# A change to a kernel

A Trainium2 kernel in raw Bass. Each change is traced through the code before it is run; then its result is given, and at the end why.

## The inputs

From the reference program:

~~~python
D_MODEL = 1024
BATCH = 1
SEQ = 512
DEPTH = 1
D_MIX = D_MODEL
SB_HEAD_DIM = 64
D_SB = D_MIX // 2
SB_HEADS = D_SB // SB_HEAD_DIM
BLOCK_Q = 128
D_LRU = D_MIX // 4
LRU_BLOCKS = 4
LRU_BLOCK = D_LRU // LRU_BLOCKS
LRU_CONV_WIDTH = 4
LRU_C = 8.0
D_CONF = D_MIX // 4
CONF_CONV_WIDTH = 31
D_IN = 3 * D_SB + 2 * D_LRU + 2 * D_CONF
N_GROUPS = 4
EXPERTS_PER_GROUP = 8
N_EXPERTS = N_GROUPS * EXPERTS_PER_GROUP
TOP_K_FINE = 2
D_EXPERT = D_MODEL // 2
MOE_BLOCK = 256
EPS = 1e-6
CTX_LEN = 256
GRID_W = 64
MIX_W = D_MODEL
F_W = MIX_W // 2
F_GROUPS = 4
F_GROUP_W = F_W // F_GROUPS
DN_W = MIX_W - F_W
DN_HEADS = 4
DK = DN_W // DN_HEADS
DV = DN_W // DN_HEADS
QK_W = DN_HEADS * DK
V_W = DN_HEADS * DV
CONV_CH = 2 * QK_W + V_W
W_IN = F_W + CONV_CH + V_W + 4 * DN_HEADS
CONV_K = 3
CHUNK = 64
N_EXPERTS_2 = N_GROUPS * EXPERTS_PER_GROUP
TOP_K = 2
D_EXPERT_2 = D_MODEL // 2
MOE_BLOCK_2 = 128
_drawn_inputs = setup_inputs
def setup_inputs(seed=0):
    out = dict(first_inputs(seed))
    for name, value in second_inputs(seed + 1).items():
        if name != "x":
            out[name + "_2"] = value
    return out
def setup_inputs(seed=0):
    import zlib
    import numpy as np
    out = dict(_drawn_inputs(seed))
    spreads = {}
    factors = {'lru_ba': 8.0,
     'lru_bx': 6.032,
     'conf_ln_b': 3.786,
     'conf_pw_b': 2.976,
     'ctx_2': 8.0,
     'c_ctx_2': 8.0,
     'b_mod_2': 6.599,
     'norm1_g_2': 8.0,
     'onorm_g_2': 8.0,
     'norm2_g_2': 8.0,
     'b_group_2': 8.0,
     'b_router_2': 8.0,
     'final_g_2': 2.84}
    for name, (base, spread) in spreads.items():
        noise = np.random.default_rng([zlib.crc32(name.encode()), seed]).standard_normal(out[name].shape)
        drawn = base * np.exp(spread * noise) if base else spread * noise
        out[name] = jnp.asarray(drawn.astype(out[name].dtype))
    for name, factor in factors.items():
        out[name] = (out[name] * factor).astype(out[name].dtype)
    return out
~~~

## The kernel

This version passes the check below. Parts that the changes do not touch are left out, as marked.

~~~python
from contextlib import ExitStack
import concourse.bass as bass
from concourse import mybir
ALU = mybir.AluOpType
ACT = mybir.ActivationFunctionType
F32 = mybir.dt.float32
I32 = mybir.dt.int32
U32 = mybir.dt.uint32
AX = mybir.AxisListType.X
P = 128
T = 512
D = 1024
KD = D // P
TT = T // P
HD = 64
# ... lines 16 to 30 left out
RANK = [next(_rest) if r is None else r for r in RANK]
# ... lines 32 to 35 left out
LASTB = [{p: n for n, (p, _) in enumerate(b)} for b in BLOCKS]
FIRSTB = [{p: n for n, (p, _) in reversed(list(enumerate(b)))} for b in BLOCKS]
# ... lines 38 to 49 left out
PARAMS = [
    ("g1", KD), ("gq", 1), ("gk", 1), ("lcw", 2 * CW), ("lcb", 2), ("lba", 2), ("lbx", 2), ("lam", 2),
# ... lines 52 to 63 left out
MATS = ["ident", "ones", "lt", "le", "ge", "gtd", "ltd", "gtl", "ltl", "blk", "nge", "nones", "blk16"]
# ... lines 65 to 77 left out
def build(nc, a, out):
    with ExitStack() as ctx:
# ... lines 80 to 82 left out
        def S(name):
            if name not in sems:
                sems[name] = ctx.enter_context(nc.semaphore(name))
            return sems[name]
# ... lines 87 to 91 left out
        mats = sb("mats", [P, len(MATS), P])
        rw = sb("rw", [P, 2, KD, NR])
        gw = sb("gw", [P, KD, 16])
        smallf = sb("smallf", [P, 740])
        smalli = sb("smalli", [P, 144 + NOV + 1 + NE], I32)
        psum = [ctx.enter_context(nc.psum_tensor(f"bank{i}", [P, 512], F32)) for i in range(8)]
        modd = dram("modd", (2, 6 * D))
        xnd = [dram(f"xnd{m}", (T, D)) for m in range(2)]
        yd = [dram(f"yd{m}", (2 * T, D)) for m in range(2)]
        x2d = dram("x2d", (T, D))
        diag = dram("diag", (2, 16, 8, 16, 16))
        M = {n: mats[:, i, :] for i, n in enumerate(MATS)}
        def pcol(name, j=0, w=1):
            c = PCOL[name][0] + j
            return par[:, c:c + w]
# ... lines 107 to 119 left out
        eps, one, gq8, lam8, lamt = small(1), small(1), small(1), small(2), small(4)
        ssq, rstd, cs = small(4), small(4), small(2 * KD)
        mAn, mBn, mAp, mBp = small(KD), small(KD), small(KD), small(KD)
        aX, aC = small(KD), small(KD)
        mc = chunks(small(8 * KD), KD)
        MC = ["x0", "x1", "x3", "x4", "x3p", "x4p", "c0", "c1"]
# ... lines 126 to 147 left out
        for n, u in enumerate(U_MOD):
            plain[u] = cols(a["w_mod"], n)
        for n, u in enumerate(U_IN):
# ... lines 151 to 155 left out
        second = [cols(a["w_in_2"], n) for n in (2, 1, 3, 0, 4)]
        second += [a["dft"].rearrange("(c p) n -> p c n", p=P)]
        U_K, U_Q, U_V, U_FX, U_Z, U_DFT = range(U_F, U_F + 6)
        second += [None, None, None] + [cols(a["w_out_2"], n) for n in range(2)]
        U_TILES, U_OUT2 = U_F + 6, U_F + 9
        for n, v in enumerate(second):
            plain[U_F + n] = v
        U_MOE[1] = U_F + len(second)
        used_by = {}
        def unit(u, rows=KD):
            s = u % RING
            return ring[:, s * UNIT:(s + 1) * UNIT].rearrange("p (c n) -> p c n", c=rows)
# ... lines 168 to 180 left out
        def home(m, j, p):
            i = STREAM[m].index((j, p))
            rows = 4 if j == 2 else KD
            if m == 0:
                return unit(U_MOE[0] + i, rows), landed(U_MOE[0] + i)
            spot, turn = SPOT[i % NBUF], i // NBUF
            if spot < RING:
                sem, count = landed(U_MOE[1] + spot)
                return unit(U_MOE[1] + spot, rows), (sem, count + 16 * turn)
            sem, earlier = ((S("ctx_in"), 1), (S("ctx_w"), 2), (S("held"), 0))[spot - RING]
            return area(ARENA[spot - RING], 0, UNIT).rearrange("p (c n) -> p c n", c=rows), (sem, 16 * (earlier + turn + 1))
        def spent(m, j, p):
            return S("gu_done") if j < 2 else S("y_done"), BASE[m] + LASTB[m][p] + 1
        for i, (j, p) in enumerate(STREAM[0]):
# ... lines 195 to 201 left out
        far = area(2, 3712, P)
# ... lines 203 to 230 left out
        x_tok = chunks(area(1, 0, 4096), D)
        xn_tok = chunks(area(2, 0, 4096), D)
# ... lines 233 to 260 left out
        at_block = [chunks(area(5, 1536, 2 * TT * (n + 1)), n + 1) for n in NBLK]
        from_block = [chunks(area(5, 2048, 2 * TT * (n + 1)), n + 1) for n in NBLK]
        over = area(5, 0, NE * (T // CAP - 1)).rearrange("p (e j) -> p e j", e=NE)
        in_place, in_soon = (chunks(area(*at, 2 * TT * CAP), CAP) for at in ((5, 512), (4, 3072)))
# ... lines 265 to 270 stand in the diff
        hT0 = chunks(area(0, 0, 4096), T)
        wkc, wvc = (chunks(area(i, 0, 4096), 512) for i in (0, 2))
        hTc = chunks(area(3, 0, 2048), CTX)
        csq = chunks(area(3, 2048, 2048), CTX)
# ... lines 275 to 283 left out
        ZC = {i: n for n, i in enumerate((0, 1, 4, 5, 6, 7, 9, 10, 11))}
# ... lines 285 to 287 left out
        junk = area(5, 1536, D)
# ... lines 289 to 323 left out
        g2row, b2row = area(3, 0, D), area(3, 2 * D, D)
        mixt = [area(3, D + 512 * i, 512) for i in range(2)]
        def heads(ap):
            return ap.rearrange("p (h n) -> p h n", h=4)
        def hd(ap, h):
            return ap[:, P * h:P * h + P]
# ... lines 330 to 344 left out
        def _(pe):
# ... lines 346 to 350 left out
            def colsum(banks, name, mat, tiles, ready, val, n=T):
                b = banks.deal(pe, name)
                pe.wait_ge(S(ready), val)
                for i, t in enumerate(tiles):
                    mm = pe.matmul(b[:, 0:n], mat, t, start=(i == 0), stop=(i == len(tiles) - 1))
# ... lines 356 to 362 left out
            def four(banks, name, si, lhs, rhs):
                b = banks.deal(pe, f"{name}{si}")
                for h in range(4):
                    mm = pe.matmul(hd(b, h), lhs(h) if callable(lhs) else hd(lhs, h),
                                   rhs(h) if callable(rhs) else hd(rhs, h), start=True, stop=True)
# ... lines 368 to 370 left out
            def context():
# ... lines 372 to 401 left out
                for n in range(4, 12):
                    w = wkc if n < 8 else wvc
                    if n == 5:
                        b = CV.deal(pe, "cums")
                        pe.wait_ge(S("gval"), 1)
                        for t in range(TC):
                            pe.matmul(b[:, 8 * t:8 * t + 4], M["le"], gval[:, t, 0:4], start=True, stop=True)
                            pe.matmul(b[:, 8 * t + 4:8 * t + 8], M["ge"], gval[:, t, 4:8], start=True, stop=True)
# ... lines 410 to 425 left out
                for n, tiles in enumerate(pairs_c):
                    both = [(d, 2 * n + d, Zc[d], slice(P * tiles[d], P * tiles[d] + P), tiles[d]) for d in range(2)]
                    yield
                    for d, si, z, tok, tau in both:
                        four(CV, "row", si, lambda h: gval[:, tau, 4 * d + h:4 * d + h + 1].to_broadcast([P, P]),
                             lambda h: M["le"] if d == 0 else M["ge"])
# ... lines 432 to 435 left out
                    for d, si, z, tok, tau in both:
                        b = CV.deal(pe, f"DT{si}")
                        pe.wait_ge(S("dl_ready"), si + 1)
                        for h in range(4):
                            mm = pe.transpose(hd(b, h), hd(z[ZC[5]], h), M["ident"])
# ... lines 441 to 529 left out
                    used(U_MOD[n], V, f"mod{n}")
            b = C.deal(pe, "ss_x")
            pe.wait_ge(S("consts"), 3)
            for k in range(0, KD, 2):
# ... lines 534 to 540 stand in the diff
                pe.wait_ge(S("h_ready"), k + 1)
                mm = pe.matmul(b[:, :], w[:, k, 0:P], xT[:, k, :], start=(k == 0), stop=(k == KD - 1))
            mm.then_inc(V.full, 1)
            feature(V, "xr1", w, P, xT)
# ... lines 545 to 547 left out
            w = use(U_IN[4])
            for c in range(2):
                feature(C, f"cg{c}", w, 256 + P * c, xT)
            for c in range(2):
# ... lines 552 to 558 stand in the diff
                    pe.matmul(b[:, :], lbd[:, 2 * g + c, :], xconv[:, c, :], start=True, stop=True)\
                      .then_inc(C.full, 1)
            for n in range(8):
                if n == 4:
# ... lines 563 to 596 left out
            def scores(h):
# ... lines 598 to 600 left out
                r = HD * (h % 2)
                for c in (0, 1, 3, 2):
                    pe.matmul(zpart(z, c), qk[r:r + HD, 4 + h // 2, P * c:P * c + P],
                              qk[r:r + HD, h // 2, P * c:T], start=(c != 3), stop=False,
                              skip_group_check=True)
                for c in range(4):
                    mm = pe.matmul(zpart(z, c)[:, 0:P], M["ident"], far, start=False, stop=True,
# ... lines 608 to 618 left out
            def values(h):
                o = psum[6 + (h // 2) % 2]
                r = HD * (h % 2)
# ... lines 622 to 626 left out
                for c in range(4):
                    mm = pe.matmul(o[r:r + HD, P * c:T], vtok[:, c, HD * h:HD * h + HD], kpart(wb[h % 2], c),
                                   start=(c == 0), stop=(c == 3), skip_group_check=True)
                mm.then_inc(S("o_ready"), 1)
            pe.wait_ge(S("lam_neg"), 2)
# ... lines 632 to 646 left out
            def turn_tile(m, t):
                pe.wait_ge(V.free, V.at(f"out{'AB'[m]}1{t}"))
                for half in range(2):
                    b = C.deal(pe, f"turn{m}{t}{half}")
                    for j in range(4):
                        k = 4 * half + j
                        mm = pe.transpose(hd(b, j), x_tok[:, t, P * k:P * k + P], M["ident"])
# ... lines 654 to 828 left out
            def moe(m):
# ... lines 830 to 851 left out
                if m:
# ... lines 853 to 860 left out
                    for i, name in enumerate(("rbase", "rcap")):
# ... lines 862 to 869 left out
            for t in range(TT):
                pe.wait_ge(S("rms_ready"), TT + t + 1)
                for half, banks in enumerate((C, V)):
                    b = banks.deal(pe, f"turnX{t}{half}")
                    for j in range(4):
                        k = 4 * half + j
                        mm = pe.matmul(hd(b, j), x_tok[:, t, P * k:P * k + P], diag_r[:, t, :], start=True, stop=True)
                    mm.then_inc(banks.full, 1)
            pe.wait_ge(C.free, C.at(f"turnX{TT - 1}0"))
            pe.wait_ge(V.free, V.at(f"turnX{TT - 1}1"))
            b = V.deal(pe, "gatesT0")
            for k in range(KD):
                r = 64 * (k % 2)
                mm = pe.matmul(b[r:r + 16, :], gw[:, k, :], hT0[:, k, :], start=(k < 2), stop=(k >= KD - 2),
# ... lines 884 to 898 left out
            def log_decays():
                b = V.deal(pe, "cums")
                pe.wait_ge(S("gval"), 2)
                for t in range(TT):
                    g = gval[:, TC + t]
                    pe.matmul(b[:, 8 * t:8 * t + 4], M["le"], g[:, 0:4], start=True, stop=True)
                    pe.matmul(b[:, 8 * t + 4:8 * t + 8], M["ge"], g[:, 4:8], start=True, stop=True)
# ... lines 906 to 918 left out
            def decay_rows(t):
                for d in range(2):
                    four(C, f"row{d}", t, lambda h: gval[:, TC + t, 4 * d + h:4 * d + h + 1].to_broadcast([P, P]),
                         lambda h: M["le"] if d == 0 else M["ge"])
            for i in range(16):
                if i < 12:
                    n = QKV[i]
                    w = use(U_QKV[n // 4 * 4])
                    feature(V, f"px{n}", w, P * (n % 4), hT0)
                    used(U_QKV[n // 4 * 4], V, f"px{n}")
                else:
                    feature(V, f"f{i - 12}", use(U_FX), P * (i - 12), hT0)
# ... lines 931 to 949 left out
            for g in range(4):
                feature(C, f"z{g}", use(U_Z), P * g, hT0)
# ... lines 952 to 989 left out
            def fourier(g):
# ... lines 991 to 995 left out
                for odd, (c0, s0, s1) in enumerate(BINS):
                    for s in (2 * odd, 2 * odd + 1):
                        pe.matmul(b[:, c0:s0], AB[:, s, g, 0:P], w[:, s, 0:s0 - c0], start=(s == 0), stop=(s % 2 == 1),
# ... lines 999 to 1037 left out
            def turn_o(i):
                b = C.deal(pe, f"ot{TORDER[i]}")
                pe.wait_ge(S("o_scaled"), i + 1)
                for h in range(4):
                    mm = pe.transpose(hd(b, h), hd(o_tok[:, TORDER[i]], h), M["ident"])
# ... lines 1043 to 1045 left out
            for n in range(2):
# ... lines 1047 to 1057 left out
                if n == 0:
# ... lines 1059 to 1063 left out
                    for i, t in enumerate(TORDER):
# ... lines 1065 to 1068 left out
                used(U_OUT2 + n, V, f"outB{n}{TORDER[-1]}")
            moe(1)
        @block.sync
        def _(sp):
# ... lines 1073 to 1079 stand in the diff
            expert_weights = [(split_weights(a["w_gate" + x], KD), split_weights(a["w_up" + x], KD),
                               split_weights(a["w_down" + x], 4)) for x in ("", "_2")]
            def load_e(m, i, e=None):
                j, p = STREAM[m][i]
# ... lines 1084 to 1086 left out
                    sp.wait_ge(*used_by[U_MOE[0] + i - RING])
                elif i >= NBUF:
                    sp.wait_ge(*spent(m, *STREAM[m][i - NBUF]))
                elif SPOT[i] < RING:
# ... lines 1091 to 1102 stand in the diff
                if plain[u] is None:
                    sp.sem_inc(landed(u)[0], 16)
                    return
# ... lines 1106 to 1111 stand in the diff
            sp.dma_start(pw, a["pw"].rearrange("(c p) n -> p c n", p=P)).then_inc(S("parts1"), 16)
            for u in range(1, 17):
                load(u)
            sp.wait_ge(V.free, V.at("mod11"))
# ... lines 1116 to 1121 left out
            for i, (v, r, j) in enumerate([(nat, 0, 0), (nat, 0, 1), (nat, 0, 3), (nat, 0, 4),
# ... lines 1123 to 1131 left out
            sp.dma_start(x_tok, a["x"].rearrange("(t p) d -> p t d", p=P)).then_inc(S("x_again"), 16)
            def experts(m):
# ... lines 1134 to 1138 left out
                for i, t in enumerate(TORDER if m else range(TT)):
# ... lines 1140 to 1152 left out
                for i in range(NBUF if m else RING, len(STREAM[m])):
# ... lines 1154 to 1157 left out
                    if m and i == NBUF:
                        for r in range(2):
                            half, at = slice(CAP * r, CAP * r + CAP), 5 * D + 512 * r
                            sp.dma_start(m5[half], modd[0:1, at:at + 512].partition_broadcast(CAP)).then_inc(S("rows"), 16)
                            sp.dma_start(b5[half], a["bmod"][:, at:at + 512].partition_broadcast(CAP)).then_inc(S("rows"), 16)
# ... lines 1163 to 1165 left out
                with nc.sync.Fori(0, (NOV + 1) // 2) as i:
                    for q in range(2):
                        with sp.If(n_over > i * 2 + q):
                            settle(sp, beyond_y, i * 2 + (q + 1))
                            e = sp.value_load(ovt[0:1, bass.ds(i * 2 + q, 1)], min_val=0, max_val=NE - 1)
                            for j, w in enumerate(expert_weights[m]):
# ... lines 1172 to 1179 left out
            load_y(0, yg2)
# ... lines 1181 to 1183 left out
            sp.dma_start(x2d.rearrange("(t p) d -> p t d", p=P), x_tok).then_inc(S("x2_out"), 16)
# ... lines 1185 to 1208 left out
            sp.dma_start(x_tok, x2d.rearrange("(t p) d -> p t d", p=P)).then_inc(S("x2_again"), 16)
            sp.dma_start(g2row, modd[0:1, 2 * D:3 * D].partition_broadcast(P)).then_inc(S("x2_again"), 16)
            sp.dma_start(b2row, a["bmod"][:, 2 * D:3 * D].partition_broadcast(P)).then_inc(S("x2_again"), 16)
# ... lines 1212 to 1216 left out
            experts(1)
            sp.wait_ge(C.free, len(C.names))
            sp.wait_ge(S("y_taken"), BASE[1] + NB[1])
# ... lines 1220 to 1230 stand in the diff
            def experts(m):
                pool.wait_ge(CV.free, CV.at(f"soon{m}"))
                pool.wait_ge(S("xn_out"), 16 * TT * (m + 1))
# ... lines 1234 to 1287 left out
            for t in range(TT):
                pool.wait_ge(S("at_raw"), t + 1)
                for d in range(2):
                    pool.tensor_tensor(heads(E[d][t]), heads(E[d][t]), bc(M["le" if d == 0 else "ge"], 1, [P, 4, P]),
                                       ALU.mult).then_inc(S("at_ready"), 1)
            pool.wait_ge(S("solved"), 1)
            for tiles in pairs[1:]:
                for d, t in enumerate(tiles):
# ... lines 1296 to 1301 left out
            for n, tiles in enumerate(pairs):
                for d in range(2):
                    def scaled(col):
                        return bc(col[:, TC + tiles[d], 4 * d:4 * d + 4], 2, [P, 4, P])
                    if n >= 2:
                        pool.wait_ge(V.full, V.at(f"O2{d}{n - 2}"))
                    pool.tensor_tensor(heads(VX[n % 2][d]), Vtok[:, tiles[d]], scaled(beta), ALU.mult)\
                        .then_inc(S("kv_scaled"), 1)
                    if n + 1 < N2:
                        pool.tensor_tensor(heads(KD_[n % 2][d]), Ktok[:, tiles[d]], scaled(kds), ALU.mult)\
# ... lines 1312 to 1314 left out
        def _(act):
            def chain(ins):
                chained[0] += 1
                ins.then_inc(S("act_chain"), 1)
                act.wait_ge(S("act_chain"), chained[0])
            chained = [0]
            A = act.activation
            def take(name, banks=C):
                act.wait_ge(banks.full, banks.at(name))
                return banks.bank(name)
# ... lines 1325 to 1329 left out
            def context():
# ... lines 1331 to 1334 left out
                take_root("ss_ctx", croot, D, n=CTX, banks=CS)
# ... lines 1336 to 1407 left out
                    yield
            act.wait_ge(S("consts"), 2)
            act.preload_act_table_set(LN_EXP)
            for k in range(KD):
# ... lines 1412 to 1418 stand in the diff
            A(nega, pcol("alog", 0, 8), ACT.Exp).then_inc(S("lam_ln"), 1)
            A(cs, par[:, PCOL["cvec"][0]:PCOL["cvec"][0] + 2 * KD], ACT.Silu).then_inc(S("silu_c"), 1)
            for c in range(2):
                A(xge[:, c, :], take(f"xg{c}")[:, :], ACT.Gelu_apprx_tanh).then_inc(C.free, 1)
# ... lines 1423 to 1434 left out
            def qk_root(n):
                if n >= 2:
                    act.wait_ge(S("qk_ready"), n - 1)
                take_root(f"ss_qk{n}", root[:, n % 2, :], HD)
# ... lines 1439 to 1505 left out
            def tokens(m, order):
                act.preload_act_table_set(LN_EXP)
                for t in order:
                    act.wait_ge(V.free, V.at(f"out{'AB'[m]}1{t}"))
                    chain(A(xn_tok[:, order[-1], :], x_tok[:, t, :], ACT.Square, accum_out=ssq[:, t:t + 1]))
# ... lines 1511 to 1513 left out
                    chain(A(rstd[:, t:t + 1], ssq[:, t:t + 1], ACT.Ln, bias=eps, scale=1.0 / D))
                    A(rstd[:, t:t + 1], rstd[:, t:t + 1], ACT.Exp, scale=-0.5).then_inc(S("rms_ready"), 1)
# ... lines 1516 to 1561 left out
            for t in range(TT + 1):
                if t < TT:
                    act.wait_ge(S("x2_ready"), t + 1)
                    chain(A(junk, x_tok[:, t, :], ACT.Square, accum_out=ssq[:, t:t + 1]))
                    chain(A(rstd[:, t:t + 1], ssq[:, t:t + 1], ACT.Ln, bias=eps, scale=1.0 / D))
                    chain(A(rstd[:, t:t + 1], rstd[:, t:t + 1], ACT.Exp, scale=-0.5))
                    A(diag_r[:, t, :], M["ident"], ACT.Copy, scale=rstd[:, t:t + 1]).then_inc(S("rms_ready"), 1)
                if t:
                    b = take(f"turnX{t - 1}0")
                    for k in range(4):
                        ins = A(hT0[:, k, P * (t - 1):P * t], hd(b, k), ACT.Identity, scale=aX[:, k:k + 1],
# ... lines 1573 to 1582 left out
            def decays2(t):
                for d in range(2):
                    b = take(f"row{d}{t}")
                    for h in range(4):
                        ins = A(hd(E[d][t], h), hd(b, h), ACT.Abs, bias=gcum[:, TC + t, 4 * d + h:4 * d + h + 1],
# ... lines 1588 to 1642 left out
            def o_root(i):
# ... lines 1644 to 1646 left out
                for h in range(4):
                    ins = A(hd(Gs[0][i], h), hd(o_tok[:, t], h), ACT.Square, accum_out=r[:, h:h + 1])
# ... lines 1649 to 1679 left out
            for t in range(TT):
                act.wait_ge(S("x4_ready"), t + 1)
                chain(A(yg[t][0], x_tok[:, t, :], ACT.Square, accum_out=ssq[:, t:t + 1]))
                chain(A(rstd[:, t:t + 1], ssq[:, t:t + 1], ACT.Ln, bias=eps, scale=1.0 / D))
                A(rstd[:, t:t + 1], rstd[:, t:t + 1], ACT.Exp, scale=-0.5).then_inc(S("rms4"), 1)
        @block.vector
        def _(dve):
            chained = [0]
            def chain(ins):
                chained[0] += 1
                ins.then_inc(S("dve_chain"), 1)
                dve.wait_ge(S("dve_chain"), chained[0])
            def take(name, banks=V):
                dve.wait_ge(banks.full, banks.at(name))
                return banks.bank(name)
            def own(name, banks=V):
                dve.wait_ge(banks.free, banks.at(name))
            def thin(name, n, sizes, buf):
                at = 0
                for i, size in enumerate(sizes):
# ... lines 1700 to 1704 left out
            TTo, TS, STT, CP = dve.tensor_tensor, dve.tensor_scalar, dve.scalar_tensor_tensor, dve.tensor_copy
# ... lines 1706 to 1709 left out
            def context():
# ... lines 1711 to 1717 left out
                for k in range(KD):
                    TS(hTc[:, k, :], hTc[:, k, :], aC[:, k:k + 1], mc[:, MC.index("c0"), k:k + 1], ALU.mult, ALU.add)\
# ... lines 1720 to 1729 left out
                STT(gtot[:, 0:TC], gcum[:, 0:TC], -1.0, gcum[:, 0:TC], ALU.mult, ALU.min).then_inc(S("gate_neg"), 1)
                for n in range(4, 12):
                    if n == 4:
                        dve.wait_ge(S("gate_ln"), 1)
                        chain(STT(gval[:, 0:TC], gcum[:, 0:TC], 0.0, gtot[:, 0:TC], ALU.max, ALU.add))
# ... lines 1735 to 1750 left out
                    chain(TS(coc, padc[:, 0:CTX], pcol("cw2", 9 * n + 3), None, ALU.mult))
                    chain(STT(coc, padc[:, 1:CTX + 1], pcol("cw2", 9 * n + 4), coc, ALU.mult, ALU.add))
                    STT(coc, padc[:, 2:CTX + 2], pcol("cw2", 9 * n + 5), coc, ALU.mult, ALU.add).then_inc(S("conv2x"), 1)
# ... lines 1754 to 1757 left out
                for n, tiles in enumerate(pairs_c):
                    both = [(d, 2 * n + d, {i: Zc[d][ZC[i]] for i in ZC}, tiles[d]) for d in range(2)]
# ... lines 1760 to 1763 left out
                    for d, si, z, tau in both:
                        chain(TTo(heads(z[0]), heads(take(f"row{si}", CV)[:, :]), cols4(gcum, d, tau), ALU.subtract))
                        dve.sem_inc(CV.free, 1)
                        TS(z[0], z[0], 0.0, None, ALU.max).then_inc(S("dec_arg"), 1)
# ... lines 1768 to 1835 left out
            dve.memset(one, 1.0).then_inc(S("consts"), 1)
            dve.memset(ones_now, 1.0).then_inc(S("consts"), 1)
            dve.memset(upad[:, :, 0:FW - 1], 0.0)
            chain(dve.memset(xrp[:, :, 0:CW - 1], 0.0))
# ... lines 1840 to 1850 stand in the diff
                    for g in range(4):
                        ins = CP(modv[32 * g:32 * g + 2, P * n:P * n + P], b[32 * g:32 * g + 2, 0:P])
                    ins.then_inc(V.free, 1)
            dve.wait_ge(C.free, C.at("ss_x"))
            for k in range(KD):
                STT(xT[:, k, :], xT[:, k, :], pcol("g1", k), root[:, 0, :], ALU.mult, ALU.mult)\
                    .then_inc(S("h_ready"), 1)
            dve.wait_ge(S("lam_ln"), 2)
            STT(lam8, lamt[:, 0:2], -8.0, lamt[:, 2:4], ALU.mult, ALU.add).then_inc(S("lam8"), 1)
            TS(nega, nega, -1.0, None, ALU.mult)
# ... lines 1861 to 1863 left out
            for c in range(2):
                o = xconv[:, c, :]
                chain(TS(o, xrp[:, c, 0:T], pcol("lcw", CW * c), pcol("lcb", c), ALU.mult, ALU.add))
                for j in range(1, CW):
                    ins = STT(o, xrp[:, c, j:j + T], pcol("lcw", CW * c + j), o, ALU.mult, ALU.add)
# ... lines 1869 to 1876 left out
            def taps(n0, n1):
                for n in range(n0, n1):
                    c, j = n // FW, n % FW
                    o = dwo[:, c, :]
                    if j == 0:
                        chain(TS(o, upad[:, c, 0:T], pcol("dww", FW * c), pcol("dwb", c), ALU.mult, ALU.add))
                    else:
                        ins = STT(o, upad[:, c, j:j + T], pcol("dww", FW * c + j), o, ALU.mult, ALU.add)
                        if j < FW - 1:
                            chain(ins)
                        else:
                            ins.then_inc(S("dwconv"), 1)
            def qk_norm(n):
# ... lines 1890 to 1896 stand in the diff
            chain(dve.reciprocal(ld, ld))
            STT(lt_, lt_, -2.0, ld, ALU.mult, ALU.mult).then_inc(S("lru_q"), 1)
            TTo(li, li, xconv, ALU.mult)
            at = 0
            for n, more in enumerate((0, 5, 4, 5, 7, 7, 7, 7)):
# ... lines 1902 to 1921 left out
            def y_norm(tile, ks):
                for k in ks:
                    STT(yT(k), yT(k), pcol("gout", k), tile, ALU.mult, ALU.mult).then_inc(S("outA_ready"), 1)
# ... lines 1925 to 1929 left out
            for c in range(2):
                STT(dwo[:, c, :], b[:, :], -1.0 / 256, dwo[:, c, :], ALU.mult, ALU.add).then_inc(S("ln_centred"), 1)
# ... lines 1932 to 1938 left out
            def scored(h):
# ... lines 1940 to 1943 left out
                for b, w in ((0, 512), (1, 512), (2, 256)):
                    s_ = slice(512 * b, 512 * b + w)
                    STT(spb[h % 2][:, s_], z[b][:, 0:w], 0.0, lnb[:, s_], ALU.max, ALU.add).then_inc(S("sp_raw"), 1)
# ... lines 1947 to 1963 left out
            for name, o in (("x1", aX), ("c1", aC)):
                STT(o, mc[:, MC.index(name), :], 1.0, pcol("h1n", 0, KD), ALU.add, ALU.mult)
            def normed(m, order, i):
                dve.wait_ge(S("rms_ready"), 2 * TT * m + i + 1)
                t = order[i]
                TS(xn_tok[:, t, :], x_tok[:, t, :], rstd[:, t:t + 1], None, ALU.mult).then_inc(S(f"xn{m}"), 1)
            def logit(m, order, i):
# ... lines 1971 to 1973 left out
                if m:
                    STT(lg[:, t, :], b[:, 0:NR], rstd[:, t:t + 1], pcol("rbias", 0, NR), ALU.mult, ALU.add)\
                        .then_inc(V.free, 1)
                else:
                    TS(lg[:, t, :], b[:, 0:NR], rstd[:, t:t + 1], None, ALU.mult).then_inc(V.free, 1)
            dve.wait_ge(S("x_again"), 16)
            for n in range(2):
                for t in range(TT):
                    o = x_tok[:, t, 512 * n:512 * n + 512]
# ... lines 1983 to 1987 left out
            def experts(m, order):
                gain, shift = mAp, (mBp if m else None)
                n0 = BASE[m]
                def take_y(n):
# ... lines 1992 to 1994 left out
                    STT(ys[q], Y[:, :], share[:, n:n + 1], m5, ALU.mult, ALU.mult).then_inc(S("y_taken"), 1)
                def affine_x(n):
# ... lines 1997 to 2001 left out
                    if shift is not None:
# ... lines 2003 to 2013 left out
                chain(STT(t16, oh, -100.0, bc(pcol("io4", 0, NG), 1, [P, TT, NG]), ALU.mult, ALU.add))
                chain(dve.tensor_reduce(mn, t16, AX, ALU.min))
                TS(gi, mn, 100.0, None, ALU.add)
# ... lines 2017 to 2033 left out
                chain(STT(eid, bc(gi, 2, [P, TT, 2]), float(EG), eidf, ALU.mult, ALU.add))
# ... lines 2035 to 2040 left out
                chain(TS(den, ev, 1.0, None, ALU.add))
# ... lines 2042 to 2045 left out
                if m:
                    STT(key[:, 0:NE], b[:, TT * NE:TT * NE + NE], float(NE), pcol("keyr", 0, NE), ALU.mult, ALU.add)
                    chain(STT(key[0:NE, NE:NE + 1], b[0:NE, TT * NE + NE:TT * NE + NE + 1], float(NE),
                              pcol("keyc")[0:NE], ALU.mult, ALU.add))
                    TS(by_rank[0:NE, 0:NE], key[0:NE, 0:NE], key[0:NE, NE:NE + 1], None, ALU.is_lt)\
                        .then_inc(S("compared"), 1)
                for e in range(2):
                    ins = STT(soon[:, TT * e:TT * e + TT], b[:, 0:TT * NE].rearrange("p (t n) -> p t n", n=NE)[:, :, e], 1.0,
                              pick[:, :, e], ALU.add, ALU.mult)
                chain(ins)
                chain(TS(soon, soon, -float(CAP + 1), None, ALU.add))
# ... lines 2057 to 2061 left out
                def first_slots():
                    b = take(f"soon{m}", CV)
                    TS(slots_any[:, 0:2], b[0:CAP, 0:2], NOWHERE, T - 1.0, ALU.add, ALU.min).then_inc(CV.free, 1)
# ... lines 2065 to 2067 left out
                if m:
                    b = take("order")
                    chain(CP(key[0:NE, NE + 1:NE + 2], b[0:NE, NE:NE + 1]))
                    TS(of_rank[0:NE, 0:NE], b[0:NE, 0:NE], pcol("iop")[0:NE], None, ALU.is_equal)
                    TS(of_rank[0:NE, NE:2 * NE], pcol("io32", 0, NE)[0:NE], key[0:NE, NE + 1:NE + 2], None, ALU.is_equal)\
# ... lines 2073 to 2090 left out
                if m:
                    cap = bc_row[:, NE:2 * NE]
                    chain(TS(b1, b1, float(CAP), float(CAP * NB[m]), ALU.mult, ALU.add))
# ... lines 2094 to 2097 left out
                else:
                    chain(STT(b1, b1, float(CAP), pcol("base1", 0, NE), ALU.mult, ALU.add))
                    chain(STT(sm, rk, float(CAP), bc(b1, 1, [P, TT, NE]), ALU.is_ge, ALU.mult))
# ... lines 2101 to 2113 left out
                chain(STT(place, place, -float(CAP), s12, ALU.mult, ALU.add))
# ... lines 2115 to 2124 left out
                chain(TS(ovf[0:1, 0:NOV], ovf[0:1, 0:NOV], float(NE - 1), None, ALU.min))
# ... lines 2126 to 2128 left out
                def slots():
# ... lines 2130 to 2132 left out
                    TS(slots_any[:, 2:nblk], step_[0:CAP, 2:nblk], NOWHERE, None, ALU.add).then_inc(CV.free, 1)
                def spots():
# ... lines 2135 to 2138 left out
                    TS(homes_any[:, 0:nblk], step_, 2.0, pcol("halfc"), ALU.mult, ALU.add).then_inc(CV.free, 1)
# ... lines 2140 to 2147 left out
                for n in range(NB[m]):
# ... lines 2149 to 2159 left out
                    if m and n == 1:
                        dve.wait_ge(S("rows"), 16 * 4)
# ... lines 2162 to 2171 left out
                with nc.vector.Fori(0, NOV) as i:
                    with dve.If(n_over > i):
# ... lines 2174 to 2176 left out
                        if shift is not None:
# ... lines 2178 to 2183 left out
                        if m:
                            dve.wait_ge(S("beyond_y1"), i + 3)
                            STT(ys_beyond, Y[:, :], stage_w, m5, ALU.mult, ALU.mult).then_inc(baton, 1)
# ... lines 2187 to 2190 left out
            for g, name, o in (("h2n", "x4", mAn), ("h2p", "x4p", mAp)):
                STT(o, mc[:, MC.index(name), :], 1.0, pcol(g, 0, KD), ALU.add, ALU.mult)
            CP(mBn, mc[:, MC.index("x3"), :])
            CP(mBp, mc[:, MC.index("x3p"), :]).then_inc(S("gains"), 1)
            dve.wait_ge(S("gains"), 2)
# ... lines 2196 to 2211 stand in the diff
                i_ = QKV.index(n)
                dve.wait_ge(S("root2"), i_ + 1)
                o = q2[:, n, :] if n < 4 else k2[:, n - 4, :]
                STT(o, co[i_ % 4], P ** -0.5 if n < 4 else 1.0, rootn[i_ % 2], ALU.mult, ALU.mult)\
# ... lines 2216 to 2220 left out
            for i in range(12):
                n = QKV[i]
                if i == 1:
# ... lines 2224 to 2227 left out
                    STT(gtot[:, xs_], gcum[:, xs_], -1.0, gcum[:, xs_], ALU.mult, ALU.min).then_inc(S("gate_neg"), 1)
                    dve.wait_ge(S("gate_ln"), 2)
                    chain(STT(gval[:, xs_], gcum[:, xs_], 0.0, gtot[:, xs_], ALU.max, ALU.add))
# ... lines 2231 to 2237 left out
                chain(TS(o8, pad[:, 0:8, 0:64], pcol("cw2", 9 * n), None, ALU.mult))
                for j in range(1, 9):
                    ins = STT(o8, pad[:, j // 3:j // 3 + 8, j % 3:j % 3 + 64], pcol("cw2", 9 * n + j), o8,
# ... lines 2241 to 2256 left out
                if 7 <= i <= 10:
                    t = i - 7
                    b = take(f"kk{t}")
                    for d in range(2):
                        dve.wait_ge(S("dec_exp"), 4 + 2 * t + d + 1)
                        for h in range(4):
                            at = P * (4 * t + h)
                            ins = STT(Mt[d][:, at:at + P], hd(b, h), beta[:, TC + t, 4 * d + h:4 * d + h + 1],
                                      hd(E[d][t], h), ALU.mult, ALU.mult)
# ... lines 2266 to 2297 left out
            for d, t in enumerate(pairs[0]):
# ... lines 2299 to 2332 left out
            for n in range(N2):
                ahead = inverse(n + 1) if n + 1 < N2 else iter(())
                for d in range(2):
# ... lines 2336 to 2342 left out
                    if t in seen:
                        for h in range(4):
                            o = hd(o_tok[:, t], h)
                            ins = STT(o, hd(b, h), egc[:, TC + t, 4 * d + h:4 * d + h + 1], o, ALU.mult, ALU.add)
# ... lines 2347 to 2382 left out
            for n in range(2):
                for i, t in enumerate(TORDER):
                    o = x_tok[:, t, 512 * n:512 * n + 512]
                    chain(TTo(mixt[i % 2], take(f"outB{n}{t}")[:, :], g2row[:, 512 * n:512 * n + 512], ALU.mult))
                    TTo(o, mixt[i % 2], o, ALU.add).then_inc(V.free, 1)
                    if n and i == TT - 2:
                        logit(1, TORDER, 0)
            for i in range(TT - 1):
# ... lines 2391 to 2411 stand in the diff
    same = p // 16 == f // 16
    m = {
        "ident": p == f, "ones": p == p + 0 * f, "lt": p < f, "le": p <= f, "ge": p >= f,
        "gtd": (p > f) & same, "ltd": (p < f) & same, "gtl": (p > f) & ~same, "ltl": (p < f) & ~same,
        "blk16": same,
        "blk": p // HD == f // HD, "nge": -1.0 * (p >= f), "nones": -1.0 + 0 * (p + f),
# ... lines 2418 to 2433 left out
def kernel(**inputs):
# ... lines 2435 to 2443 left out
    def rows(v):
# ... lines 2445 to 2447 left out
    parts = {
        "g1": nat(i["norm1_g"][0]), "gq": np.tile(i["q_norm_g"][0], 2)[:, None],
# ... lines 2450 to 2458 left out
        "rbias": rows(np.concatenate([i["b_group_2"][0], i["b_router_2"][0]])),
        "dtb": rows(i["dt_bias_2"][0]), "alog": rows(i["a_log_2"][0]),
        "io32": rows(np.arange(NE, dtype=f32)), "base0": rows(CAP * np.arange(NE, dtype=f32)),
        "base1": rows(CAP * (NE - 1 - np.arange(NE, dtype=f32))), "io4": rows(np.arange(NG, dtype=f32)),
        "io15": rows(np.arange(NOV, dtype=f32)),
        "tokg": np.tile(np.arange(T, dtype=f32).reshape(TT, P), (2, 1)).T - NOWHERE,
        "toks": np.arange(2 * T, dtype=f32).reshape(2 * TT, P).T - NOWHERE, "slot0": rows(CAP * np.arange(max(NBLK) + 1, dtype=f32)),
        "io64": rows(np.arange(CAP, dtype=f32) - CAP),
# ... lines 2467 to 2474 left out
    parts.update(keyr=rows(ahead), keyc=down_rows(ahead), iop=down_rows(by_e),
                 rbase=down_rows([CAP * FIRSTB[1][p] for p in at_rank]),
                 rcap=down_rows([CAP * (2 if p in TWICE_AT else 1) for p in at_rank]))
    b_mod = i["b_mod_2"][0].reshape(6, D)
# ... lines 2479 to 2483 left out
    for g, w in enumerate((i["lru_wa"][0], i["lru_wx"][0])):
        for n in range(4):
            r = HD * (n % 2)
            lbd[r:r + HD, 2 * g + n // 2, r:r + HD] = w[n]
# ... lines 2488 to 2491 left out
    arrays = {
        "par": np.concatenate([parts[n] for n, _ in PARAMS], axis=1),
        "mats": square_matrices(), "csc": chan, "dft": pos, "lbd": lbd.reshape(P, -1),
# ... lines 2495 to 2501 left out
        "fg": i["final_g_2"][None, :],
# ... lines 2503 to 2507 left out
    out = nc.dram_tensor("out", (T, D), F32, kind="ExternalOutput").ap()
    build(nc, aps, out)
    r = run_bass_kernel_spmd(nc, [{f"in_{n}": v for n, v in arrays.items()}], core_ids=[0])
    return r.results[0]["out"].reshape(1, T, D)
~~~

## The check

Each version is built for the chip and then run in the instruction-level simulator with its race detector on. The run must end, and the outputs must be finite and agree with the reference within bounds. A version can fail by a data race, a semaphore race, a deadlock, NaN or inf, wrong values, a read of memory that it has not written, or a refusal by the build. The simulator fills memory that was never written with NaN and refuses most reads of bytes that still belong to an earlier tile. The race detector takes semaphore waits and drains, with what follows from them, as order. Queue order serves between TensorE's matmuls and transposes, except in the row-tile case below; on another engine it does not order a compute instruction's write after an earlier compute instruction's read, whatever the distance. It also counts as data races, when nothing orders them, two engines on one PSUM bank and 32-partition quadrant, reads included; two matmuls from different row tiles of one tiling mode into one bank and quadrant; and two Pool instructions in which different Q7 cores both read or both write the same 16 partitions, the cores being counted from each operand's start partition. A wait on an engine's compute instruction covers its earlier compute instructions. Most reads of SBUF or PSUM bytes last written under another tensor's name are refused, padding included.

## Change 1, to the kernel above

~~~diff
--- before.py
+++ after.py
@@ -265,6 +265,7 @@
         place, soon = route(2 * TT), route(2 * TT)
         steps_ = route(max(NBLK))
         ovc = area(4, 3584, NOV * NE)[0:1].rearrange("p (i e) -> p i e", e=NE)
+        PARTS = [(0, 0, D), (1, 0, D), (2, 0, D), (3, 0, D // 2), (3, D // 2, D)]
         yg = [[area(2 - 2 * (t // 2), 2048 * (t % 2) + 1024 * k, 1024) for k in range(2)] for t in range(TT)]
         share_at = chunks(area(5, 1024, 2 * TT * NBLK[1]), NBLK[1])
         m5, b5, fgrow = area(5, 2560, 512), area(5, 3072, 512), area(3, D, D)
@@ -534,7 +535,6 @@
                 pe.wait_ge(S("sq_pairs"), k // 2 + 1)
                 mm = pe.matmul(b[:, :], ones_now, sq8[:, k, :], start=(k == 0), stop=(k == KD - 2))
             mm.then_inc(C.full, 1)
-            pe.wait_ge(S("params"), 16 * 2)
             w = use(U_IN[3])
             b = V.deal(pe, "xr0")
             for k in range(KD):
@@ -552,7 +552,7 @@
                 feature(V, f"cv{c}", w, P * c, xT)
             used(U_IN[4], V, "cv1")
             pe.wait_ge(S("xconv"), 2)
-            pe.wait_ge(S("parts1"), 16 * 4)
+            pe.wait_ge(S("parts1"), 16 * 5)
             for c in range(2):
                 for g in range(2):
                     b = C.deal(pe, f"lru{c}{g}")
@@ -1073,7 +1073,6 @@
             x_cols = a["xT"].rearrange("(c p) t -> p c t", p=P)
             for j in range(TT):
                 sp.dma_start(xT[:, 2 * j:2 * j + 2], x_cols[:, 2 * j:2 * j + 2]).then_inc(S(f"y_in{j}"), 16)
-            sp.dma_start(mats[:, :, :], a["mats"].rearrange("p (n f) -> p n f", f=P)).then_inc(S("params"), 16)
             sp.dma_start(par[:, :], a["par"]).then_inc(S("params"), 16)
             def split_weights(w, chunks_):
                 return w.rearrange("e (p c) n -> e p c n", c=chunks_)
@@ -1091,12 +1090,10 @@
                     sp.wait_ge(*used_by[U_MOE[1] + SPOT[i] - RING])
                 src = w[p] if e is None else w[bass.ds(e, 1)].rearrange("e p c n -> (e p) c n")
                 sp.dma_start(dst, src).then_inc(sem, 16)
-            def load_y(m, tiles, second=None):
+            def load_y(m, tiles):
                 for t in range(TT):
                     for k in range(2):
                         sp.dma_start(tiles[t][k], yd[m][T * k + P * t:T * k + P * t + P, :]).then_inc(S(f"y_in{t}"), 16)
-                    if second and t == 0:
-                        second()
             def load(u):
                 if u >= RING:
                     sp.wait_ge(*used_by[u - RING])
@@ -1106,6 +1103,7 @@
                 rows = plain[u].shape[1]
                 sp.dma_start(unit(u, rows), plain[u]).then_inc(landed(u)[0], 16)
             load(0)
+            sp.dma_start(mats[:, :, :], a["mats"].rearrange("p (n f) -> p n f", f=P)).then_inc(S("parts1"), 16)
             sp.dma_start(lbd, a["lbd"].rearrange("p (c n) -> p c n", c=4)).then_inc(S("parts1"), 16)
             sp.dma_start(rw[:, :, :, :], a["rw"].rearrange("p (m c n) -> p m c n", m=2, c=KD)).then_inc(S("parts1"), 16)
             sp.dma_start(gw[:, :, :], a["gw"].rearrange("p (c n) -> p c n", c=KD)).then_inc(S("parts1"), 16)
@@ -1220,11 +1218,12 @@
             for q in range(2):
                 sp.wait_ge(S(f"stored{q}"), 16 * ((BASE[1] + NB[1]) // 2))
             sp.wait_ge(S("yd_done"), 2)
-            load_y(1, yg, lambda: sp.dma_start(fgrow, a["fg"].partition_broadcast(P)).then_inc(S("rows"), 16))
-            for t in range(TT):
-                sp.wait_ge(S("out_ready"), t + 1)
-                sp.dma_start(out[P * t:P * t + P, :], yg[t][1]).then_inc(S(f"out{t % 2}"), 16)
-            sp.wait_ge(S("out0"), 16 * 2)
+            load_y(1, yg)
+            sp.dma_start(fgrow, a["fg"].partition_broadcast(P)).then_inc(S("rows"), 16)
+            for i, (t, c0, c1) in enumerate(PARTS):
+                sp.wait_ge(S("out_ready"), i + 1)
+                sp.dma_start(out[P * t:P * t + P, c0:c1], yg[t][1][:, c0:c1]).then_inc(S(f"out{i % 2}"), 16)
+            sp.wait_ge(S("out0"), 16 * 3)
             sp.wait_ge(S("out1"), 16 * 2)
         @block.gpsimd
         def _(pool):
@@ -1412,7 +1411,7 @@
                 act.wait_ge(S(f"y_in{k // 2}"), 16)
                 A(sq8[:, k, :], xT[:, k, :], ACT.Square).then_inc(S("sq_x"), 1)
             take_root("ss_x", root[:, 0, :], D)
-            act.wait_ge(S("params"), 16 * 2)
+            act.wait_ge(S("params"), 16)
             act.wait_ge(S("lam_neg"), 1)
             chain(A(lamt[:, 0:2], lamt[:, 0:2], ACT.Exp))
             A(lamt[:, 0:2], lamt[:, 0:2], ACT.Ln, bias=one).then_inc(S("lam_ln"), 1)
@@ -1840,11 +1839,10 @@
             for k in range(0, KD, 2):
                 dve.wait_ge(S("sq_x"), k + 2)
                 TTo(sq8[:, k, :], sq8[:, k, :], sq8[:, k + 1, :], ALU.add).then_inc(S("sq_pairs"), 1)
-            dve.wait_ge(S("params"), 16 * 2)
+            dve.wait_ge(S("params"), 16)
             STT(lamt[:, 0:2], pcol("lam", 0, 2), -1.0, pcol("lam", 0, 2), ALU.mult, ALU.min).then_inc(S("lam_neg"), 1)
             TS(lamt[:, 2:4], pcol("lam", 0, 2), 0.0, 8.0, ALU.min, ALU.mult)
-            chain(TS(gq8, pcol("gq"), HD ** -0.5, None, ALU.mult))
-            TS(far, M["ge"], -1e9, None, ALU.mult).then_inc(S("lam_neg"), 1)
+            TS(gq8, pcol("gq"), HD ** -0.5, None, ALU.mult)
             def modulation(n0, n1):
                 for n in range(n0, n1):
                     b = take(f"mod{n}")
@@ -1890,7 +1888,8 @@
                 dve.wait_ge(C.free, C.at(f"ss_qk{n}"))
                 STT(qk[:, n, :], qk[:, n, :], gq8 if n < 4 else pcol("gk"), root[:, n % 2, :], ALU.mult, ALU.mult)\
                     .then_inc(S("qk_ready"), 1)
-            dve.wait_ge(S("parts1"), 16 * 4)
+            dve.wait_ge(S("parts1"), 16 * 5)
+            TS(far, M["ge"], -1e9, None, ALU.mult).then_inc(S("lam_neg"), 1)
             TTo(rw[:, 0], rw[:, 0], bc(pcol("g2n", 0, KD), 2, [P, KD, NR]), ALU.mult)
             dve.wait_ge(S("lru_ta"), 2)
             chain(TS(ld, lt_, -1.0, 1.0, ALU.mult, ALU.add))
@@ -2196,16 +2195,16 @@
             dve.wait_ge(S("y_done"), NB[0])
             dve.memset(pad2[0], 0.0)
             dve.memset(pad2[1], 0.0)
-            for t in range(TT + 1):
+            for t in range(TT + 2):
                 if t < TT:
                     dve.wait_ge(S(f"y_in{t}"), 16 + 32)
                     o = x_tok[:, t, :]
                     chain(STT(o, yg2[t][0], w12[:, t:t + 1], o, ALU.mult, ALU.add))
                     STT(o, yg2[t][1], w12[:, TT + t:TT + t + 1], o, ALU.mult, ALU.add).then_inc(S("x2_ready"), 1)
-                if t:
-                    b = take(f"turnX{t - 1}1")
+                if t >= 2:
+                    b = take(f"turnX{t - 2}1")
                     for k in range(4, KD):
-                        ins = TS(hT0[:, k, P * (t - 1):P * t], hd(b, k - 4), aX[:, k:k + 1],
+                        ins = TS(hT0[:, k, P * (t - 2):P * (t - 1)], hd(b, k - 4), aX[:, k:k + 1],
                                  mc[:, MC.index("x0"), k:k + 1], ALU.mult, ALU.add)
                     ins.then_inc(V.free, 1)
             def norm2(n):
@@ -2391,21 +2390,16 @@
                 normed(1, TORDER, i)
             dve.sem_inc(S("gains"), 1)
             experts(1, TORDER)
-            for t in range(TT + 1):
-                if t < TT:
-                    dve.wait_ge(S(f"y_in{t}"), 16 + 64)
-                    o = x_tok[:, t, :]
-                    for y in yg[t]:
-                        ins = TTo(o, o, y, ALU.add)
-                        if y is yg[t][0]:
-                            chain(ins)
-                    ins.then_inc(S("x4_ready"), 1)
-                if t:
-                    if t == 1:
-                        dve.wait_ge(S("rows"), 16 * 5)
-                    dve.wait_ge(S("rms4"), t)
-                    STT(yg[t - 1][1], x_tok[:, t - 1, :], rstd[:, t - 1:t], fgrow, ALU.mult, ALU.mult)\
-                        .then_inc(S("out_ready"), 1)
+            for t in range(TT):
+                dve.wait_ge(S(f"y_in{t}"), 16 + 64)
+                o = x_tok[:, t, :]
+                chain(TTo(o, o, yg[t][0], ALU.add))
+                TTo(o, o, yg[t][1], ALU.add).then_inc(S("x4_ready"), 1)
+            dve.wait_ge(S("rows"), 16 * 5)
+            for t, c0, c1 in PARTS:
+                dve.wait_ge(S("rms4"), t + 1)
+                STT(yg[t][1][:, c0:c1], x_tok[:, t, c0:c1], rstd[:, t:t + 1], fgrow[:, c0:c1], ALU.mult, ALU.mult)\
+                    .then_inc(S("out_ready"), 1)
 def square_matrices():
     import numpy as np
     p, f = np.arange(P)[:, None], np.arange(P)[None, :]
~~~

### Trace

1. The hunks in order.
 - Adds `PARTS`, five (tile, column range) entries.
 - PE loses `pe.wait_ge(S("params"), 16 * 2)` before `xr0`, and its `parts1` wait goes from 64 to 80.
 - SP: the `mats` DMA moves after `load(0)` and from `params` to `parts1`.
 - `load_y` loses its callback, and the `fgrow` DMA follows all eight y loads.
 - Output goes in five DMAs over `out0`/`out1`, with final waits 48 and 32.
 - ACT and DVE wait `params` 16.
 - DVE: `chain` is taken off the `gq8` TS, and the `far` TS moves behind the `parts1` wait (now 80).
 - DVE `turnX` evacuation lags two tiles instead of one.
 - The DVE final loop is split into a sum loop and a `PARTS` scaling loop.

2. Counts. `params` now gets one DMA, `par`, so 16 is its total. `parts1` gets mats, lbd, rw, gw, pw: 5 x 16 = 80, and both printed waits ask for the full 80. Since completion is not FIFO, only the full sum is safe, and that is what they use. Counts close.

3. Who reads `mats` before `parts1` reaches 80? On PE, `ss_x` uses `ones_now`, a memset guarded by `consts`. `xr0`, `xr1`, `cg`, `cv` use ring units and `xT`. The 80 wait precedes the lru matmuls, so later `M[...]` reads by PE follow it. On DVE, `far` reads `M["ge"]` right after its own 80 wait. ACT reads `M["ident"]` for `diag_r` after `x2_ready`, which DVE raises long after that wait. Pool reads `M["le"]` after `at_raw`, late in the second layer. Where PE's `context()` generator is first advanced is left out, so its start is not judged. The printed readers are ordered.

4. Does moving `far` starve PE? PE waits `lam_neg` 2 before scores. DVE's first increment is the lamt STT and the second is now `far`, after `parts1` and before the `lru_ta` work. DVE reaches it without needing any score. The buffer `area(2, 3712, P)` is written later than before and still ahead of its reader, so no new overlap with an earlier occupant follows. ACT's `lam_neg` wait for 1 is met by the STT as before. This closes by `pe.wait_ge(S("lam_neg"), 2)`.

5. The dropped `chain`. The old DVE order was: STT lamt[0:2] with inc `lam_neg`; TS lamt[2:4] with no increment; chain(TS gq8); far. The chain made DVE wait for `gq8`, and a wait on an engine's compute instruction covers its earlier compute instructions, so it also covered lamt[2:4]. Now neither TS has a completion wait behind it. Who reads these?
 - `gq8` is read by `qk_norm`, after `C.free` at `ss_qk{n}`. That depends on PE features fed by `h_ready`, increments of DVE instructions after the `gq8` TS. Covered.
 - lamt[2:4] is read by `STT(lam8, lamt[:, 0:2], -8.0, lamt[:, 2:4], ALU.mult, ALU.add)`. The cover must come from a wait between the two.

6. Waits on DVE between the TS on lamt[2:4] and `lam8`. `modulation` is only defined here, and no call is printed before the next statement.
 - `dve.wait_ge(C.free, C.at("ss_x"))`: raised by ACT after the `ss_x` root; that rests on PE's column sum, which rests on `sq_pairs`. Those DVE adds come before the `params` wait, so before the TS. No cover.
 - Eight STTs on `xT` increment `h_ready`, but DVE does not wait on it or on anything fed by it here.
 - `dve.wait_ge(S("lam_ln"), 2)`: raised by ACT's Ln and the `nega` Exp. ACT's inputs are `params` 16 and `lam_neg` 1. The latter is the STT on lamt[0:2], issued before the TS on lamt[2:4]. No cover either.

 So no semaphore path joins the write of lamt[2:4] to its read.

7. Could queue order settle it? Nine DVE instructions lie between, so the value will in practice have landed. The Trainium skill's VectorE page warns that the drain does not make a same-engine read-after-write safe, and reports that one intervening DVE op removed the stale read in its measurements. The check, however, takes semaphore waits and drains as order and, among compute instructions, lets queue order serve only between TensorE's matmuls and transposes, except in the row-tile case. An unfenced DVE write and DVE read of the same 2 columns is therefore a data race by that rule. The distance is the only ground for doubt. The value itself would be right.

8. The `turnX` lag. t runs 0..5. At t=2 DVE adds tile 2 and then takes `turnX01` into columns 0:128; at t=5 it takes `turnX31` into 384:512. Deadlock? `x2_ready` depends on `y_in` plus DVE's own earlier steps. At t=2 the evacuation needs `turnX01`, which needs `rms_ready` for tile 0. Even with a single V bank, PE would block at `turnX11` only until DVE frees `turnX01`, which needs nothing later from PE. ACT takes the C half, dealt before the V half. PE reads `hT0` only after `V.at("turnX31")` is freed. Closed.

9. The tail. `y_in{t}` reaches 16 + 32 + 32 = 80, matching `16 + 64`. `rows` is 4 x 16 + 16 = 80. In `PARTS`, DVE waits `rms4` t+1; ACT raised it after `x4_ready` t+1, which covers the DVE read of `yg[t][1]` before the STT overwrites it, and the x_tok sum as well. ACT's Square output goes to `yg[t][0]`, read under a `chain` beforehand. `out_ready` counts 1..5, one per part. `out0` gets i=0,2,4 (48) and `out1` gets i=1,3 (32). The two halves of tile 3 are disjoint in SBUF and DRAM. Shapes are [128, 1024] or [128, 512] on all operands. No cycle: ACT waits only on `x4_ready`. Closed.

10. Weighing. Counts, mats reads, the turnX lag and the split output hold. The one open place is lamt[2:4] into `lam8`, uncovered once `chain` left the `gq8` TS; it is met early and on every schedule. Values would still agree, so the expected failure is the race detector's report rather than wrong numbers. The remaining doubt is whether the detector counts a same-engine read after write at this distance. Forecast: a data race on `lamt`.

Verdict before the run: it fails with a data race (chance of passing: 29 in 100).

### Result

The version failed with a data race.

~~~text
RaceCondition: Single-core race (core 0)
READ(smallf) without proper synchronization with prior op WRITE(smallf) which is DVE instruction #11, but this READ is only synchronized with DVE instructions through #10.
Prior Instruction I-10074 : DVE TensorScalarPtr out=[dt.float32@smallf_set+7:[[740, 128], [1, 2]]] in=[dt.float32@par_set+24:[[687, 128], [1, 2]], 0, 8] op0=AluOpType.min reverse0=False op1=AluOpType.mult reverse1=False apply_transpose=False is_tensor_scalar_addr=False is_scalar_tensor_tensor=False is_tensor_tensor_scan=False negate_second_output=False 
Current Instruction I-10086 : DVE TensorScalarPtr wait:S[lam_ln]>=2 out=[dt.float32@smallf_set+3:[[740, 128], [1, 2]]] in=[dt.float32@smallf_set+5:[[740, 128], [1, 2]], -8, dt.float32@smallf_set+7:[[740, 128], [1, 2]]] op0=AluOpType.mult reverse0=False op1=AluOpType.add reverse1=False apply_transpose=False is_tensor_scalar_addr=False is_scalar_tensor_tensor=True is_tensor_tensor_scan=False negate_second_output=False  update:S[lam8]++1
~~~

## Trying a fix

Step 6 found this. The message's DVE instruction #11 is the TS writing `lamt[:, 2:4]` (`smallf`+7); #10 is the STT that raises `lam_neg`, and the `lam_ln` wait before `lam8` reaches only that. Issuing the TS first puts it under the same increment without restoring `chain`.

~~~diff
--- before.py
+++ after.py
@@ -1841,6 +1841,6 @@
                 TTo(sq8[:, k, :], sq8[:, k, :], sq8[:, k + 1, :], ALU.add).then_inc(S("sq_pairs"), 1)
             dve.wait_ge(S("params"), 16)
+            TS(lamt[:, 2:4], pcol("lam", 0, 2), 0.0, 8.0, ALU.min, ALU.mult)
             STT(lamt[:, 0:2], pcol("lam", 0, 2), -1.0, pcol("lam", 0, 2), ALU.mult, ALU.min).then_inc(S("lam_neg"), 1)
-            TS(lamt[:, 2:4], pcol("lam", 0, 2), 0.0, 8.0, ALU.min, ALU.mult)
             TS(gq8, pcol("gq"), HD ** -0.5, None, ALU.mult)
             def modulation(n0, n1):
~~~

ACT waits for `lam_neg` 1 before the Ln and Exp that raise `lam_ln` to 2, so the wait at `lam8` now covers both writes of `lamt`. The two instructions touch different columns and no count changes. `gq8` is covered by the later `chain` in the `xconv` loop. What remains is a fault hidden behind this one, most likely an early read of `mats` in the left-out parts of `context()`. Chance of passing: 86 in 100.

The patched version passed the check.

The run confirms the swap: it passes with the race on `lamt` gone; the patched version was not run on a chip. It cures the fault, because `lam_neg` now comes after both writes of `lamt`. It adds no wait, keeps the change whole, and gives up only an earlier `lam_neg` increment, by one instruction. The feared early read of `mats` in the left-out lines of `context()` was a guess and did not show.

## Why change 1 failed

The rule that decides the case is the check's own: semaphore waits and drains count as order, and among compute instructions queue order serves only between TensorE's matmuls and transposes, except in the row-tile case. In the passing kernel `chain(TS(gq8, ...))` protected the pair, since a wait on an engine's compute instruction covers its earlier compute instructions. On the chip harm is not shown, as the intervening DVE instructions make a stale value unlikely; the failing version was not run on one.

The trace in hindsight. The forecast before the run was right, and by the true cause: steps 5 and 6 hold. The run also settles step 7's doubt whether distance excuses a same-engine read after write; in this check it does not. Its "nine DVE instructions" recounts as `gq8` plus eight STTs, if no `modulation` call stands between, and none is printed. Step 3 left the start of `context()` open because its lines are left out, and step 4's claim that no new overlap arises for `far` rests on unprinted occupants of that area; the patched version passed with both unchanged.

To carry over. When a completion wait is taken off an instruction, list the earlier reads and writes of that engine that it also covered, whether or not they carry an increment. For each later access that conflicts with one of them, find another wait or drain that covers it, or queue order where the check lets that serve.
